# A change to a kernel

A Trainium2 kernel in raw Bass for eight cores. Each change is traced through the code before it is run; then its result is given, and at the end why.

## The inputs

From the reference program:

~~~python
D_MODEL = 1024
BATCH = 1
SEQ = 1024
DEPTH = 1
CHUNK = 64
Q_BLOCK = 128
HEAD_DIM = 64
NORM_EPS = 1e-6
DA_HEADS = 4
DA_QK_WIDTH = DA_HEADS * 2 * HEAD_DIM
DA_V_WIDTH = DA_HEADS * 2 * HEAD_DIM
SW_HEADS = 8
SW_KV_HEADS = 2
SW_WINDOW = 128
SW_PREV_CHUNKS = SW_WINDOW // CHUNK - 1
SW_Q_WIDTH = SW_HEADS * HEAD_DIM
SW_KV_WIDTH = SW_KV_HEADS * HEAD_DIM
SSM_INNER = D_MODEL
SSM_HEAD_DIM = 64
SSM_HEADS = SSM_INNER // SSM_HEAD_DIM
SSM_GROUPS = 2
SSM_STATE = 128
SSM_CONV = 4
SSM_CONV_DIM = SSM_INNER + 2 * SSM_GROUPS * SSM_STATE
MLP_HIDDEN = 4 * D_MODEL
N_BRANCHES = 3
IN_SPLITS = (DA_QK_WIDTH, DA_QK_WIDTH, DA_V_WIDTH,
             SW_Q_WIDTH, SW_KV_WIDTH, SW_KV_WIDTH,
             SSM_INNER, SSM_CONV_DIM, SSM_HEADS,
             N_BRANCHES * D_MODEL)
D_IN_PROJ = sum(IN_SPLITS)
BRANCH_WIDTHS = (DA_V_WIDTH, SW_Q_WIDTH, SSM_INNER)
BRANCH_IN = sum(BRANCH_WIDTHS)
N_ALIBI_HEADS = SW_HEADS + DA_HEADS
SW_SLOPES = ALIBI_SLOPES[:SW_HEADS]
~~~

The reference program's inputs, by name, type and shape, before any split over the cores:

~~~text
x: float32 [1, 1024, 1024]
c: float32 [1, 1024]
ada_w: float32 [1, 1024, 6144]
ada_b: float32 [1, 6144]
norm_mix_g: float32 [1, 1024]
w_in: float32 [1, 1024, 7952]
da_lambda_q1: float32 [1, 64]
da_lambda_k1: float32 [1, 64]
da_lambda_q2: float32 [1, 64]
da_lambda_k2: float32 [1, 64]
da_subln_g: float32 [1, 128]
sw_sinks: float32 [1, 8]
ssm_conv_w: float32 [1, 4, 1536]
ssm_conv_b: float32 [1, 1536]
ssm_dt_bias: float32 [1, 16]
ssm_A_log: float32 [1, 16]
ssm_D: float32 [1, 16]
ssm_norm_g: float32 [1, 1024]
w_branch: float32 [1, 2048, 1024]
w_out: float32 [1, 1024, 1024]
norm_mlp_g: float32 [1, 1024]
w_mlp1: float32 [1, 1024, 4096]
w_mlp2: float32 [1, 4096, 1024]
final_norm_g: float32 [1024]
~~~

## The kernel

This version passes the check below. Parts that the changes do not touch are left out, as marked.

~~~python
from contextlib import ExitStack
import numpy as np
import concourse.bass as bass
from concourse import mybir
F32 = mybir.dt.float32
F32R = mybir.dt.float32r
ALU = mybir.AluOpType
ACT = mybir.ActivationFunctionType
AX = mybir.AxisListType
CORES = 8
P = 128
T = 1024
D = 1024
KT = D // P
# ... lines 15 to 18 left out
HD = 64
# ... lines 20 to 22 left out
GROUPS = 2
GH = 8
HEADS = GROUPS * GH
TAPS = 4
# ... lines 27 to 31 left out
JOB_UNITS = ([("conv0", ["conv0"]), ("conv1", ["conv1"]), ("conv2", ["conv2"]), ("conv3", ["conv3"])]
             + [("z0", [f"z0{i}" for i in range(4)]), ("conv4", ["conv4"]), ("conv5", ["conv5"]),
                ("z1", [f"z1{i}" for i in range(4)]), ("conv6", ["conv6"]), ("conv7", ["conv7"]),
                ("C", ["C0", "C1"]), ("conv8", ["conv8"]), ("conv9", ["conv9"]),
                ("swq", [f"swq{i}" for i in range(4)]), ("swkv", ["swkv0", "swkv1"]), ("q", [f"q{i}" for i in range(4)])]
             + [("turn_swqk", []), ("k0", ["k0"]), ("turn_q", [])]
# ... lines 38 to 56 left out
UNIT = {u: n for n, u in enumerate(UNITS)}
UNITS_OF = {name: [UNIT[u] for u in us] for name, us in JOB_UNITS}
LAST_UNIT = {}
for _j, _name in enumerate(JOBS):
    LAST_UNIT[_name] = max([UNIT[u] for _, us in JOB_UNITS[:_j + 1] for u in us])
N_UNITS = len(UNITS)
RAW = 4
MORE_RAW = 6
RAW_STAGES = [(0, RAW), ((UNIT["gate_a00"] + RAW) // RAW * RAW, RAW + 3)]
RAW_STAGES.append((RAW_STAGES[1][0] + 2 * RAW_STAGES[1][1], RAW + MORE_RAW))
RAW_SLOT, RAW_LOAD = [], []
for _n in range(N_UNITS):
    _from, _count = [stage for stage in RAW_STAGES if stage[0] <= _n][-1]
    RAW_SLOT.append((_n - _from) % _count)
    RAW_LOAD.append(RAW_SLOT.count(RAW_SLOT[-1]))
SPLIT = 5
ADA_SUMS = [(s, h) for s in range(2, 6) for h in range(2)]
ADA_PIECES = 4
ADA_RING = 4
# ... lines 76 to 82 stand in the diff
        return False
    at = n - UNIT["branch_c10"]
    if 0 <= at <= UNIT["branch_b11"] - UNIT["branch_c10"]:
        return at == 0 or at % 2 == 1
    return n < UNIT["gate_c00"] or n % 3 == 0
LO_COUNT = []
_c = {True: 0, False: 0}
for _n in range(N_UNITS):
    _c[lo_on_pool(_n)] += 1
    LO_COUNT.append(_c[lo_on_pool(_n)])
C_GMIX, C_GMLP, C_GSSM = 0, 8, 16
C_ADAB = 24
C_CONV = C_ADAB + MODS
CONV_BLOCKS = 12
C_D = C_CONV + CONV_BLOCKS * (TAPS + 1)
C_SUBLN = C_D + HEADS
C_DTB = C_SUBLN + 1
C_ALOG = C_DTB + HEADS
# ... lines 101 to 103 left out
C_ALL = C_C + KT
K_ID, K_TRI, K_LOW, K_SUM, K_SEL, K_ALL = 0, P, 2 * P, 3 * P, 3 * P + HEADS, 3 * P + HEADS + 1
CHANNEL_TILES = 16
class Steps:
    def __init__(self, eng, sem):
        self.eng, self.sem, self.k = eng, sem, 0
    def mark(self, ins):
        ins.then_inc(self.sem, 1)
        self.k += 1
    def settle(self):
        self.eng.wait_ge(self.sem, self.k)
def build(nc, x_in, x_own_in, mix_in, ada_in, w_in, dt_in, par_in, con_in, da_tab, sw_tab, lam_in, fin_in, out):
    with ExitStack() as ctx:
        def sb(name, shape, dt=F32):
            return ctx.enter_context(nc.sbuf_tensor(name, shape, dt))
        h_hi = sb("h_hi", [P, KT, T], F32R)
        h_lo = sb("h_lo", [P, KT, T], F32R)
        raw = sb("raw", [P, RAW, D])
        w_hi = sb("w_hi", [P, SPLIT, D], F32R)
# ... lines 123 to 128 stand in the diff
        swb = sb("swb", [P, T])
        bias = sb("bias", [P, T])
        qda = sb("qda", [P, DA_HEADS * P])
        b_own = sb("b_own", [P, GROUPS * P])
        c_own = sb("c_own", [P, GROUPS * P])
        con = sb("con", [P, K_ALL])
        par = sb("par", [P, C_ALL])
        negmask = sb("negmask", [P, P])
        ones = sb("ones", [P, P])
        eps = sb("eps", [P, 1])
        w_dt = sb("w_dt_parts", [P, KT, 2, HEADS], F32R)
        mod = sb("mod", [P, MODS])
        a_mix = sb("a_mix", [P, KT])
        a_mlp = sb("a_mlp", [P, KT])
        a_da = sb("a_da", [P, 1])
        rms = sb("rms", [P, 6, KT])
        lam = sb("lam", [P, 8])
        exp_a = sb("exp_a", [P, HEADS])
        negsink = sb("negsink", [P, SW_HEADS])
        mx = sb("mx", [P, 4])
        mxp = sb("mxp", [P, 4])
        sm = sb("sm", [P, 2])
        rc = sb("rc", [P, 2])
        swm = sb("swm", [P, 6, SW_HEADS])
        sums = sb("sums", [P, 8])
        id_ = con[:, K_ID:K_ID + P]
        tri = con[:, K_TRI:K_TRI + P]
        low = con[:, K_LOW:K_LOW + P]
        sum_parts = con[0:2 * HEADS, K_SUM:K_SUM + HEADS]
        group_rows = con[:, K_SEL:K_SEL + 1]
        c_sb = par[:, C_C:C_C + KT]
        valid = par[:, C_VALID:C_VALID + NB]
        dtm = maps[:, 2, :].rearrange("p (n x) -> p n x", n=8)
        ssm_state = bias
        tok, xd, btok = (2, 3), (4, 5), (6, 7)
# ... lines 164 to 176 stand in the diff
        for name in """par_in con_in lam_in wdt_in x_in0 x_in1 x_in2 x_in3 x_in4 x_in5 x_in6 x_in7
            mix_in0 mix_in1 mix_in2 mix_in3 mix_in4 mix_in5 mix_in6 mix_in7 raw_in0 raw_in1 raw_in2 raw_in3
            raw_in4 raw_in5 raw_in6 raw_in7 raw_in8 raw_in9
            ada_in0 ada_in1 ada_in2 ada_in3 sw_tab_in da_tab_in x_own_in fin_in out_saved
            hi_ready lo_pool lo_dve unit_done v_done turn_done acc_free0 acc_free1
            dve_own ready lam_dots lam_exps sq_ready sq_used ms_ready ms_taken root_ready root_inverted root_spread rstd_ready x_scaled root_loaded
            ada_step ada_sum ada_cols mix_fed mix_rows mix_cols mix_taken mix_gain h_hi_ready h_low wdt_split dt_summed dt_saved
            edge_done tap_done b_own_ready turned tok_ready xd_ready state_done state_saved
            dt_done dt_abs dt_exp dt_ready cs_ready cs_exps decay_ready c_ready c_tapped xdo_ready
            csb_ready l_masked l_exp m_ready g_ready ydiag_done yoff_done y_part y_gated y_sq y_root y_ready mod_rest
            sw_scored sw_biased sw_negmax sw_exped sw_weighted sw_turned sw_turned_sb sw_out sw_copied
            scored biased negmax exped weighted da_turned da_turned_sb pv_done
            o_clipped o_sq o_root o_rooted o_ready
            o_hi_c o_hi_b o_hi_a merged merged_turned merged_hi merged_lo
            x1_ready x1_sq x1_ms x1_root x1_norm x1_turned x2_full x2_full_dve x2_hi x2_lo
            hid_ready hid_turned hid_hi hid_lo f_ready f_sq f_ms f_root f_gained f_inverted f_out f_out_act""".split():
            S[name] = ctx.enter_context(nc.semaphore(name))
# ... lines 194 to 228 left out
        def _(sp):
# ... lines 230 to 233 left out
            def ada_piece(p):
# ... lines 235 to 237 left out
                elif slot == ADA_PIECES - 1:
                    sp.wait_ge(S["ada_cols"], p // ADA_PIECES)
                else:
                    sp.wait_ge(S["ada_step"], p - ADA_RING + 2)
                sp.dma_start(ring[:, slot, :], ada_in[p]).then_inc(ada_s[slot], 16)
            sp.dma_start(par[:], par_in).then_inc(S["par_in"], 16)
# ... lines 244 to 258 left out
            due = {LAST_UNIT[name] + RAW + SPLIT - 1: count for name, count in ADA_AFTER.items()}
# ... lines 260 to 282 left out
        def _(pe):
# ... lines 284 to 289 left out
            def columns_job(name, where, moving_ready=None, ks=range(KT)):
                if ks[0] == 0:
                    buffer_free(name)
                for i, n in enumerate(UNITS_OF[name]):
                    split_ready(n)
                    at, start, stop = where(i)
                    pieces = [(c, min(c + HALF, stop)) for c in range(start, stop, HALF)]
                    for k in ks:
# ... lines 298 to 300 left out
                        for t, (wt, h) in enumerate(((w_hi, h_hi), (w_hi, h_lo), (w_lo, h_hi))):
                            for a, z in pieces:
                                mm = pe.matmul(result(name)[:, at + a - start:at + z - start], wt[:, n % SPLIT, w], h[:, k, a:z],
# ... lines 304 to 311 left out
                    n = units[i]
                    split_ready(n)
                    for kk in range(2):
                        k = first + 2 * i + kk
                        if tile_ready is not None:
                            tile_ready(k)
                        w = slice(kk * HALF, (kk + 1) * HALF)
                        for t, (x, wt) in enumerate(((h_hi, w_hi), (h_hi, w_lo), (h_lo, w_hi))):
                            mm = pe.matmul(result(name)[:, 0:HALF], tile_of(x, k), wt[:, n % SPLIT, w],
                                           start=i == 0 and kk == 0 and t == 0, stop=n == units[-1] and kk == 1 and t == 2)
                    mm.then_inc(S["unit_done"], 1)
            def ada_columns(n, dst):
                pe.wait_ge(S["ada_sum"], ADA_PIECES * (n + 1))
                for j in range(4):
                    at = HALF + j * P
                    mm = pe.matmul(dst[:, j:j + 1], ring[:, ADA_RING - 1, at:at + P], ones[:, 0:1], start=True, stop=True)
                mm.then_inc(S["ada_cols"], 1)
# ... lines 329 to 335 stand in the diff
                    pe.wait_ge(mix_s[q % MIX_BUFFERS], 16 * (q // MIX_BUFFERS) + 16)
                    for k in range(KT):
                        g = 32 * (k % MIX_GROUPS)
                        mm = pe.matmul(st[g:g + 32, at:at + P], c_sb[:, k:k + 1].to_broadcast([P, 32]),
                                       mix_buffers[q % MIX_BUFFERS][:, k * P:(k + 1) * P],
                                       start=k < MIX_GROUPS, stop=k >= KT - MIX_GROUPS, tile_position=(0, g))
                    mm.then_inc(S["mix_fed"], 1)
            def mix_turn(j):
                pe.wait_ge(S["mix_rows"], j + 1)
                if j:
                    pe.wait_ge(S["mix_taken"], j)
                for t in range(2):
                    at = (j % 4) * 2 * P + t * P
                    mm = pe.matmul(mix_columns[:, t * KT + j:t * KT + j + 1], xtok[:, at:at + P], group_rows, start=True, stop=True)
                mm.then_inc(S["mix_cols"], 1)
            pe.wait_ge(S["ready"], 2)
            pe.wait_ge(S["sq_used"], KT)
            for c in range(NB):
                mm = pe.matmul(ms[:, c:c + 1], maps[:, 2, c * P:(c + 1) * P], ones[:, 0:1], start=True, stop=True)
# ... lines 355 to 398 left out
                                           x[:, k, a:a + HALF], start=k == 0 and t == 0, stop=k == KT - 1 and t == 1)
                if ks[-1] == KT - 1:
                    mm.then_inc(S["dt_summed"], 1)
            first_half, second_half = range(0, KT // 2), range(KT // 2, KT)
            for k in range(KT):
                if k + 2 < KT:
                    mix_rows(k + 2)
                columns_job("conv0", whole, window_ready, range(k, k + 1))
                if k + 2 < KT:
                    mix_turn(k + 2)
                columns_job("conv1", whole, None, range(k, k + 1))
                dt_window(range(k, k + 1))
            columns_job("conv2", whole, None, first_half)
            pe.wait_ge(S["con_in"], 16)
            pe.wait_ge(S["dt_saved"], 1)
            for c in range(NB):
                mm = pe.matmul(st[:, c * HEADS:(c + 1) * HEADS], area[0:2 * HEADS, 4, c * P:(c + 1) * P], sum_parts,
# ... lines 416 to 422 stand in the diff
            last = (NB - 1) * HEADS
            decays = dtm[:, 0, :]
            pe.matmul(st[:, P:P + last], low, decays[:, 0:last], start=True, stop=False)
            for c in range(NB - 2, 0, -1):
                pe.matmul(st[:, P:P + c * HEADS].rearrange("p (c h) -> p c h", h=HEADS), ones[:],
                          decays[:, c * HEADS:(c + 1) * HEADS].unsqueeze(1).to_broadcast([P, c, HEADS]),
                          start=False, stop=c == 1)
            pe.matmul(st[:, 2 * P:2 * P + HEADS], tri, decays[:, last:last + HEADS], start=True, stop=True
                      ).then_inc(S["cs_ready"], 1)
            columns_job("conv3", whole, None, second_half)
            turn(1)
# ... lines 434 to 463 stand in the diff
            state(6)
            buffer_free("swkv")
            for n in UNITS_OF["swkv"]:
                split_ready(n)
            for c in range(2):
                for k in range(KT):
                    n, w = UNITS_OF["swkv"][k // 4], slice((k % 4) * 2 * P, (k % 4 + 1) * 2 * P)
                    for t, (x, wt) in enumerate(((h_hi, w_hi), (h_hi, w_lo), (h_lo, w_hi))):
# ... lines 472 to 480 stand in the diff
                    mm = pe.transpose(result(name)[:, j * P:(j + 1) * P], src[:, j * P:(j + 1) * P], id_)
                mm.then_inc(S["turn_done"], 1)
            def spread_sums(g):
                if g:
                    pe.wait_ge(S["l_masked"], g)
                else:
                    pe.wait_ge(S["tok_ready"], 10)
                for r in range(GH):
                    h = last + g * GH + r
                    mm = pe.matmul(tr[:, r * P:(r + 1) * P], dtm[:, 0, h:h + 1].to_broadcast([P, P]), tri, start=True, stop=True)
                mm.then_inc(S["csb_ready"], 1)
            def y_diagonal(g):
                pe.wait_ge(S["m_ready"], g + 1)
                pe.wait_ge(S["l_masked"], 2)
                pe.wait_ge(S["xdo_ready"], 1)
                for r in range(GH):
                    h = g * GH + r
                    mm = pe.matmul(tr[:, h * HD:(h + 1) * HD], area[:, 4 + g, r * P:(r + 1) * P],
                                   area[:, 6, h * HD:(h + 1) * HD], start=True, stop=True)
                mm.then_inc(S["ydiag_done"], 1)
            def y_state(g):
                if g:
                    pe.wait_ge(S["y_part"], 1)
                else:
                    pe.wait_ge(S["state_saved"], 2)
                pe.matmul(st0, c_own[:, g * P:(g + 1) * P], ssm_state[:, g * HALF:(g + 1) * HALF], start=True, stop=True
                          ).then_inc(S["yoff_done"], 1)
            spread_sums(0)
            buffer_free("turn_swqk")
            pe.wait_ge(*freed("swq"))
            pe.wait_ge(*freed("swkv"))
            for j in range(6):
                src = qda[:, j * P:(j + 1) * P] if j < 4 else area[:, 1, j * P:(j + 1) * P]
                mm = pe.transpose(result("turn_swqk")[:, j * P:(j + 1) * P], src, id_)
            mm.then_inc(S["turn_done"], 1)
            columns_job("k0", whole)
# ... lines 517 to 523 stand in the diff
                own = slice(g * P, (g + 1) * P)
                mm = pe.matmul(ms[:, own], b_own[:, own], c_own[:, own], start=True, stop=True)
            mm.then_inc(S["g_ready"], 1)
            rows_job("gate_c0", own_tokens)
            columns_job("k1", whole)
            y_diagonal(0)
# ... lines 530 to 535 stand in the diff
                pe.wait_ge(*freed("turn_swqk"))
                pe.wait_ge(S["y_part"], 4)
                for i in range(4):
                    g, j = i // 2, 2 * r + i % 2
                    rows = slice(g * HD, (g + 1) * HD)
                    mm = pe.matmul((tr, st)[r][:, i * 2 * P:(i + 1) * 2 * P], swb[rows, j * P:(j + 1) * P],
                                   swb[rows, HALF:HALF + 2 * P], start=True, stop=True)
                mm.then_inc(S["sw_scored"], 1)
            def sw_turn(r):
                pe.wait_ge(S["sw_weighted"], r + 1)
                if r:
                    pe.wait_ge(S["sw_turned_sb"], r)
                for j in range(8):
                    mm = pe.transpose(tr[:, j * P:(j + 1) * P], maps[:, r, j * P:(j + 1) * P], id_)
                mm.then_inc(S["sw_turned"], 1)
            def sw_attend(r):
                pe.wait_ge(S["sw_turned_sb"], r + 1)
                pe.wait_ge(S["sw_biased"], 2)
                for i in range(4):
                    g, j = i // 2, 2 * r + i % 2
                    s = 2 * j + g
                    for c in range(2):
                        at = HALF + (2 + c) * P + g * HD
                        mm = pe.matmul(st0[:, s * HD:(s + 1) * HD], area[:, 6 + r, (2 * i + c) * P:(2 * i + c + 1) * P],
                                       swb[:, at:at + HD], start=c == 0, stop=c == 1)
# ... lines 561 to 595 left out
            def spread_job(name, at):
                buffer_free(name)
                for k in range(KT):
                    mm = pe.matmul(result(name)[:, k * P:(k + 1) * P], mod[:, at + k:at + k + 1].to_broadcast([P, P]), id_,
# ... lines 600 to 604 left out
                if h:
                    pe.wait_ge(S["da_turned_sb"], h)
                for j in range(NB):
                    mm = pe.transpose(tr[:, j * P:(j + 1) * P], softmax_map[h][:, j * P:(j + 1) * P], id_)
                mm.then_inc(S["da_turned"], 1)
            def da_attend(h):
                pe.wait_ge(S["da_turned_sb"], h + 1)
                pe.wait_ge(S["biased"], 2 * DA_HEADS - 1)
                pe.wait_ge(*freed("v2"))
                pe.wait_ge(*freed("v3"))
                wt = maps_turned[h]
                for j in range(NB):
                    at = (j % 2) * HALF + h * P
                    mm = pe.matmul(st0[:, h * P:(h + 1) * P], wt[:, j * P:(j + 1) * P], area[:, 4 + j // 2, at:at + P],
                                   start=j == 0, stop=j == NB - 1)
                mm.then_inc(S["pv_done"], 1)
            def both(hi, lo, count):
                pe.wait_ge(S[hi], count)
# ... lines 623 to 629 stand in the diff
            pe.wait_ge(S["y_ready"], 2)
            turn_job("turn_y", 8, ybuf)
            values(1)
            sw_turn(1)
            sw_attend(0)
            sw_attend(1)
            rows_job("gate_b1", own_tokens)
            da_scores(0)
            turn_job("turn_sw", 4, swb)
            values(2)
            da_scores(1)
            values(3)
            da_scores(2)
            rows_job("gate_a0", own_tokens, part=range(0, 2))
            da_turn(0)
            rows_job("gate_a0", own_tokens, part=range(2, 4))
            da_scores(3)
            rows_job("gate_a1", own_tokens, part=range(0, 1))
# ... lines 648 to 692 left out
            def hidden_turn(j):
# ... lines 694 to 699 left out
                for i in range(4):
                    at = (j % 2) * HALF + i * P
                    mm = pe.transpose(tr[:, at:at + P], ring[:, 0, at:at + P], id_)
# ... lines 703 to 715 left out
        def _(act):
# ... lines 717 to 762 left out
            def window_hi(k):
                act.wait_ge(S["x_scaled"], k + 1)
                act.activation(h_hi[:, k, :], area[:, k, :], ACT.Identity, bias=mod[:, k:k + 1]).then_inc(S["h_hi_ready"], 1)
# ... lines 766 to 774 left out
            def conv_par(i, n):
                at = C_CONV + i * (TAPS + 1) + n
                return par[:, at:at + 1]
# ... lines 778 to 787 left out
            def silu(i):
                act.wait_ge(S["turned"], i + 1)
                if i < GROUPS:
                    act.activation(area[:, btok[i], :], tr[:], ACT.Silu).then_inc(S["tok_ready"], 1)
                else:
                    j = i - GROUPS
# ... lines 794 to 811 left out
            act.activation(exp_a[:], par[:, C_ALOG:C_ALOG + HEADS], ACT.Exp).then_inc(S["dt_exp"], 1)
# ... lines 813 to 835 left out
            hi_to("C")
            act.wait_ge(S["edge_done"], 9)
            for g in range(GROUPS):
                act.activation(c_own[:, g * P:(g + 1) * P], result("C")[:, g * CW + TAPS:(g + 1) * CW], ACT.Identity,
# ... lines 840 to 844 left out
            act.wait_ge(*freed("C"))
            for g in range(GROUPS):
# ... lines 847 to 852 left out
            rows = result("swkv")[:, 0:HALF].rearrange("p (c a) -> p c a", c=2)
            blocks_of = lambda ap: ap.rearrange("p (c a) -> p c a", c=2)
            act.activation(blocks_of(area[:, 1, HALF:HALF + 2 * P]), rows[:, :, 0:P], ACT.Copy)
            act.activation(blocks_of(swb[:, HALF + 2 * P:T]), rows[:, :, P:2 * P], ACT.Copy).then_inc(freed("swkv")[0], 1)
            take("q", area[:, 1, 0:HALF], HALF, ACT.Copy)
            save_state(1)
            def decay_within(g):
                act.wait_ge(S["l_masked"], g + 1)
                for r in range(GH):
                    h = g * GH + r
                    tile = area[:, 4 + g, r * P:(r + 1) * P]
                    last = act.activation(tile, tile, ACT.Exp, bias=dtm[:, 6, HEADS + h:HEADS + h + 1])
                last.then_inc(S["l_exp"], 1)
            decay_within(0)
            take("turn_swqk", swb[:, 0:HALF + 2 * P], HALF + 2 * P, ACT.Copy)
            take("k0", area[:, 0, :], T, ACT.Copy)
            decay_within(1)
# ... lines 870 to 876 stand in the diff
            take("k2", area[:, 2, :], T, ACT.Copy)
            gate("b", 0)
            hi_to("k3")
            act.wait_ge(S["y_gated"], 2)
            for g in range(GROUPS):
                cols = slice(g * HALF, (g + 1) * HALF)
                act.activation(area[:, 6, cols], ybuf[:, cols], ACT.Square, accum_out=sums[:, g:g + 1]).then_inc(S["y_sq"], 1)
            act.wait_ge(S["y_sq"], GROUPS)
            root(sums[:, 2:4], sums[:, 0:2], HALF, S["y_root"])
            act.dma_start(bias[:], da_tab[0]).then_inc(S["da_tab_in"], 16)
            take("k3", area[:, 3, :], T, ACT.Copy)
            def sw_exp(r):
                act.wait_ge(S["sw_negmax"], r + 1)
                for i in range(4):
                    s = 4 * r + i
                    p = maps[:, r, i * 2 * P:(i + 1) * 2 * P]
                    act.activation(p, p, ACT.Exp, bias=swm[:, 1, s:s + 1], scale=SCALE, accum_out=swm[:, 3, s:s + 1])
# ... lines 894 to 897 left out
            def turned_y():
                act.wait_ge(*job_done("turn_y"))
                for j in range(8):
                    act.activation(o_tile(h_hi, 8 + j), result("turn_y")[:, j * P:(j + 1) * P], ACT.Identity,
                                   scale=par[:, C_GSSM + j:C_GSSM + j + 1]).then_inc(S["o_hi_c"], 1)
# ... lines 903 to 972 left out
            act.dma_start(ring[:, 1, :], fin_in).then_inc(S["fin_in"], 16)
# ... lines 974 to 986 left out
            for n in range(2):
                x2_hi(n)
                act.wait_ge(S["x1_turned"], 2)
                for k in (4 + 2 * n, 5 + 2 * n):
                    blk = slice(k * P, (k + 1) * P)
                    step = act.activation(area[:, 5, blk], result("turn_x1")[:, blk], ACT.Identity, bias=mod[:, 24 + k:25 + k],
                                          scale=a_mlp[:, k:k + 1])
# ... lines 994 to 999 left out
            for j in range(8):
                take(f"up{j}", ring[:, 0, (j % 2) * HALF:(j % 2 + 1) * HALF], HALF, ACT.Relu)
# ... lines 1002 to 1019 left out
        def _(dve):
            own = Steps(dve, S["dve_own"])
            tt, stt, ts = dve.tensor_tensor, dve.scalar_tensor_tensor, dve.tensor_scalar
# ... lines 1023 to 1038 left out
            own.mark(ts(a_da[:], par[:, C_SUBLN:C_SUBLN + 1], DA_OUT, None, ALU.mult))
            own.mark(ts(negsink[:], par[:, C_SINK:C_SINK + SW_HEADS], -1.0, None, ALU.mult))
            for k in range(KT):
# ... lines 1042 to 1044 left out
                else:
                    dve.wait_ge(S["sq_used"], k)
                    tt(maps[:, 2, :], maps[:, 2, :], maps[:, k % 2, :], ALU.add).then_inc(S["sq_used"], 1)
# ... lines 1048 to 1054 left out
            dve.tensor_copy(rms[:, 0, :], ms[:, 0:NB]).then_inc(S["ms_taken"], 1)
# ... lines 1056 to 1058 left out
            own.mark(ts(negmask[:], tri, -1.0, -NEG, ALU.add, ALU.mult))
            summed = [0]
            def ada_sum(piece, loaded, i, before, start=0):
# ... lines 1062 to 1065 left out
                else:
                    dve.wait_ge(S["ada_sum"], summed[0])
                    stt(out=first, in0=first, scalar=c_sb[:, 2 * i:2 * i + 1], in1=before[:, HALF:T],
                        op0=ALU.mult, op1=ALU.add).then_inc(S["ada_step"], 1)
                dve.wait_ge(S["ada_step"], summed[0] + 1)
                stt(out=second, in0=second, scalar=c_sb[:, 2 * i + 1:2 * i + 2], in1=first, op0=ALU.mult, op1=ALU.add
                    ).then_inc(S["ada_sum"], 1)
                summed[0] += 1
            def ada_piece(p):
                slot = p % ADA_RING
                ada_sum(ring[:, slot], (ada_s[slot], 16 * (p // ADA_RING) + 16), p % ADA_PIECES, ring[:, (p - 1) % ADA_RING])
            piece = [0]
            def ada_after(name):
                for _ in range(ADA_AFTER[name]):
                    ada_piece(piece[0])
                    piece[0] += 1
            def mix_gain(j):
                tiles = lambda ap: ap.rearrange("p (a b) -> p a b", a=2)[:, :, j:j + 1]
                dve.wait_ge(S["mix_cols"], j + 1)
                tt(tiles(mod[:, 0:2 * KT]), tiles(mix_columns), tiles(par[:, C_ADAB:C_ADAB + 2 * KT]), ALU.add
                   ).then_inc(S["mix_taken"], 1)
                dve.wait_ge(S["mix_taken"], j + 1)
                stt(out=a_mix[:, j:j + 1], in0=mod[:, KT + j:KT + j + 1], scalar=1.0, in1=par[:, C_GMIX + j:C_GMIX + j + 1],
                    op0=ALU.add, op1=ALU.mult).then_inc(S["mix_gain"], 1)
            def x_scaled(k):
                dve.wait_ge(S["mix_gain"], k + 1)
                stt(out=area[:, k, :], in0=area[:, k, :], scalar=a_mix[:, k:k + 1], in1=rstd, op0=ALU.mult, op1=ALU.mult
                    ).then_inc(S["x_scaled"], 1)
            def h_low(k):
                dve.wait_ge(S["h_hi_ready"], k + 1)
                stt(out=h_lo[:, k, :], in0=area[:, k, :], scalar=mod[:, k:k + 1], in1=h_hi[:, k, :].bitcast(F32),
                    op0=ALU.add, op1=ALU.subtract).then_inc(S["h_low"], 1)
# ... lines 1098 to 1111 left out
            for q in range(2):
                v = ybuf[:, 2 * q * HD:2 * (q + 1) * HD]
                dve.tensor_tensor_reduce(ybuf[:, (4 + q) * HD:(5 + q) * HD], v[:, 0:HD], v[:, HD:2 * HD], 1.0, 0.0,
                                         ALU.mult, ALU.add, lam[:, q:q + 1]).then_inc(S["lam_dots"], 1)
            def conv_par(i, n):
                at = C_CONV + i * (TAPS + 1) + n
                return par[:, at:at + 1]
            def conv(i):
# ... lines 1120 to 1126 left out
                for s in range(1, TAPS):
                    step = stt(out=dst[:, s:T], in0=psum[:, 0:T - s], scalar=conv_par(i, TAPS - 1 - s), in1=dst[:, s:T],
                               op0=ALU.mult, op1=ALU.add)
# ... lines 1130 to 1143 left out
            ada_after("conv1")
            heads = lambda ap: of(ap, HEADS)
            dve.wait_ge(S["dt_done"], 1)
            own.mark(tt(heads(dtm[:, 3, :]), heads(st[:, 0:P]),
                        par[:, C_DTB:C_DTB + HEADS].unsqueeze(1).to_broadcast([P, NB, HEADS]), ALU.add))
            own.settle()
            stt(out=dtm[:, 1, :], in0=dtm[:, 3, :], scalar=-1.0, in1=dtm[:, 3, :], op0=ALU.mult, op1=ALU.max
# ... lines 1151 to 1154 left out
            own.mark(ts(lam[:, 5:6], lam[:, 4:5], -LAM_INIT, None, ALU.add))
            dve.wait_ge(S["dt_exp"], 1)
            e_, s_, s2, q_ = (dtm[:, n, :] for n in (2, 4, 6, 7))
            own.mark(ts(q_, e_, 2.0, None, ALU.add))
# ... lines 1159 to 1166 left out
            for odd in (13, 11, 9, 7, 5, 3):
                own.settle()
                own.mark(stt(out=q_, in0=q_, scalar=1.0 / odd, in1=s2, op0=ALU.add, op1=ALU.mult))
            own.settle()
            own.mark(stt(out=q_, in0=q_, scalar=1.0, in1=s_, op0=ALU.add, op1=ALU.mult))
            own.mark(ts(dtm[:, 3, :], dtm[:, 3, :], 0.0, None, ALU.max))
            own.settle()
            own.mark(stt(out=q_, in0=q_, scalar=2.0, in1=dtm[:, 3, :], op0=ALU.mult, op1=ALU.add))
# ... lines 1175 to 1178 left out
            stt(out=heads(dtm[:, 0, :]), in0=heads(dt_), scalar=-1.0, in1=exp_a[:].unsqueeze(1).to_broadcast([P, NB, HEADS]),
                op0=ALU.mult, op1=ALU.mult).then_inc(S["dt_ready"], 1)
            conv(2)
            ada_after("conv2")
# ... lines 1183 to 1188 left out
            ada_after("conv3")
            conv(4)
            dt_x(1)
            ada_after("conv4")
            conv(5)
            dt_x(2)
            ada_after("conv5")
            dt_x(3)
            conv(6)
            ada_after("conv6")
            conv(7)
            dt_x(4)
            ada_after("conv7")
            dve.wait_ge(*job_done("C"))
            c_psum = of(result("C")[:, 0:GROUPS * CW], CW)
            edge = c_psum[:, :, 0:TAPS]
            tt(edge, edge, valid[:, NB - 2:NB - 1].unsqueeze(2).to_broadcast([P, GROUPS, TAPS]), ALU.mult
               ).then_inc(S["edge_done"], 1)
            dve.wait_ge(S["c_tapped"], GROUPS)
            for s in range(1, TAPS):
                for g in range(GROUPS):
                    dst = c_own[:, g * P:(g + 1) * P]
                    step = stt(out=dst, in0=c_psum[:, g, TAPS - s:CW - s], scalar=conv_par(10 + g, TAPS - 1 - s), in1=dst,
                               op0=ALU.mult, op1=ALU.add)
                    if s < TAPS - 1 or g == 0:
                        own.mark(step)
                if s < TAPS - 1:
                    own.settle()
            step.then_inc(freed("C")[0], 1)
            dt_x(5)
            ada_after("C")
            conv(8)
            ada_after("conv8")
            conv(9)
            dt_x(6)
            ada_after("conv9")
            dt_x(7)
            dve.wait_ge(S["tok_ready"], 10)
            dve.wait_ge(S["state_done"], 4)
            tt(of(area[:, 6, :], HD), of(xtok[:], HD), dtm[:, 4, last:last + HEADS].unsqueeze(2).to_broadcast([P, HEADS, HD]),
# ... lines 1229 to 1239 stand in the diff
                tt(of(area[:, 4 + g, :], P), of(tr[:], P), negmask[:].unsqueeze(1).to_broadcast([P, GH, P]), ALU.add
                   ).then_inc(S["l_masked"], 1)
            def weigh_decays(g):
                dve.wait_ge(S["l_exp"], g + 1)
                dve.wait_ge(S["g_ready"], 1)
                tt(of(area[:, 4 + g, :], P), of(area[:, 4 + g, :], P),
                   ms[:, g * P:(g + 1) * P].unsqueeze(1).to_broadcast([P, GH, P]), ALU.mult).then_inc(S["m_ready"], 1)
            def gather_y(g):
                cols = slice(g * HALF, (g + 1) * HALF)
                y = area[:, 7, cols]
                dve.wait_ge(S["yoff_done"], g + 1)
                tt(of(y, HD), of(st0, HD), dtm[:, 6, g * GH:(g + 1) * GH].unsqueeze(2).to_broadcast([P, GH, HD]), ALU.mult
                   ).then_inc(S["y_part"], 1)
                dve.wait_ge(S["ydiag_done"], g + 1)
                dve.wait_ge(S["y_part"], 2 * g + 1)
                tt(y, y, tr[:, cols], ALU.add).then_inc(S["y_part"], 1)
                dve.wait_ge(S["y_part"], 2 * g + 2)
                own.mark(tt(y, y, xtok[:, cols], ALU.add))
                own.settle()
                tt(ybuf[:, cols], ybuf[:, cols], y, ALU.mult).then_inc(S["y_gated"], 1)
            mask_sums(0)
            lo_to("q")
            mask_sums(1)
            lo_to("k0")
# ... lines 1264 to 1272 stand in the diff
            own.settle()
            for g in range(GROUPS):
                cols = slice(g * HALF, (g + 1) * HALF)
                ts(ybuf[:, cols], ybuf[:, cols], sums[:, 4 + g:5 + g], None, ALU.mult).then_inc(S["y_ready"], 1)
            def sw_soften(r):
                now = slice(4 * r, 4 * r + 4)
                dve.wait_ge(S["sw_scored"], r + 1)
                dve.wait_ge(S["sw_tab_in"], 16)
                tt(maps[:, r, :], (tr, st)[r][:], maps[:, r, :], ALU.add).then_inc(S["sw_biased"], 1)
                dve.wait_ge(S["sw_biased"], r + 1)
                own.mark(dve.tensor_reduce(swm[:, 0, now], of(maps[:, r, :], 2 * P), AX.X, ALU.max))
                own.settle()
                own.mark(stt(out=swm[:, 1, now], in0=swm[:, 0, now], scalar=-SCALE, in1=negsink[:, now], op0=ALU.mult,
                             op1=ALU.min))
                own.settle()
                tt(swm[:, 2, now], swm[:, 1, now], negsink[:, now], ALU.subtract).then_inc(S["sw_negmax"], 1)
            def sw_weigh(r):
                now = slice(4 * r, 4 * r + 4)
                dve.wait_ge(S["sw_exped"], r + 1)
                own.mark(tt(swm[:, 5, now], swm[:, 3, now], swm[:, 4, now], ALU.add))
                own.settle()
                own.mark(dve.reciprocal(swm[:, 5, now], swm[:, 5, now]))
                own.settle()
# ... lines 1296 to 1301 stand in the diff
            sw_weigh(1)
            def turned_y():
                for j in range(8):
                    dve.wait_ge(S["o_hi_c"], 4 * (j // 4) + 4)
                    step = stt(out=o_tile(h_lo, 8 + j), in0=result("turn_y")[:, j * P:(j + 1) * P],
                               scalar=par[:, C_GSSM + j:C_GSSM + j + 1], in1=o_tile(h_hi, 8 + j).bitcast(F32),
                               op0=ALU.mult, op1=ALU.subtract)
                step.then_inc(freed("turn_y")[0], 1)
            pairs = lambda ap: ap.rearrange("p (a c) -> p a c", a=2)
            def turned_sw():
                dve.wait_ge(S["o_hi_b"], 1)
                tt(h_lo[:, 2:4, 0:2 * P], pairs(result("turn_sw")[:, 0:HALF]), h_hi[:, 2:4, 0:2 * P].bitcast(F32), ALU.subtract
                   ).then_inc(freed("turn_sw")[0], 1)
            def da_bias(h, m):
                col = 2 * (h % 2) + m
                p = softmax_map[h] if m == 0 else xtok[:]
                dve.wait_ge(S["scored"], 2 * h + m + 1)
                dve.tensor_tensor_reduce(p, (st, tr)[m][:], bias[:], SCALE, NEG, ALU.add, ALU.max, mxp[:, col:col + 1]
# ... lines 1320 to 1326 left out
            def da_weigh(h, biased=False):
# ... lines 1328 to 1334 left out
                stt(out=softmax_map[h], in0=softmax_map[h], scalar=rc[:, 0:1], in1=xtok[:], op0=ALU.mult, op1=ALU.add
                    ).then_inc(S["weighted"], 1)
                dve.wait_ge(S["weighted"], h + 1)
            def gated(b, h):
                name, cols = f"branch_{b}{h}", slice(h * HALF, (h + 1) * HALF)
                gate = branch_gate[b][:, cols]
# ... lines 1341 to 1346 left out
                if b != "c":
                    step = tt(merged, branch_gate["c"][:, cols] if b == "b" else merged, gate, ALU.add)
# ... lines 1349 to 1375 left out
            own.mark(dve.tensor_reduce(rms[:, 0:2, 0:DA_HEADS], bias[:].rearrange("p (a h e) -> p a h e", a=2, e=P), AX.X, ALU.add))
# ... lines 1377 to 1380 left out
            own.mark(ts(few, big, -1.0, 1.0, ALU.mult, ALU.add))
            own.mark(tt(sq2, sq2, big, ALU.mult))
            own.settle()
            own.mark(stt(out=fac, in0=big, scalar=2.0 ** -30, in1=few, op0=ALU.mult, op1=ALU.add))
# ... lines 1385 to 1388 left out
            tt(s1, few, sq2, ALU.add).then_inc(S["o_root"], 1)
# ... lines 1390 to 1402 left out
            stt(out=h_lo[:, 0:2, 0:2 * P], in0=pairs(result("turn_da")[:, 0:HALF]), scalar=a_da[:, 0:1],
# ... lines 1404 to 1415 left out
            def residual(name, h, gate_rows, spare, signal):
# ... lines 1417 to 1420 left out
                tt(residual_rows[:, cols], residual_rows[:, cols], spare[:, cols], ALU.add).then_inc(signal, 1)
            dve.wait_ge(*freed("rows_mix"))
            dve.wait_ge(S["x_own_in"], 16)
            def first_mean(sum_, squared, signal):
                dve.wait_ge(squared, 1)
                ts(sums[:, 2:3], sum_, 1.0 / D, EPS, ALU.mult, ALU.add).then_inc(signal, 1)
# ... lines 1427 to 1438 left out
            for k in range(4):
                blk = slice(k * P, (k + 1) * P)
                step = ts(area[:, 5, blk], result("turn_x1")[:, blk], a_mlp[:, k:k + 1], mod[:, 24 + k:25 + k], ALU.mult, ALU.add)
# ... lines 1442 to 1454 left out
            for j in range(8):
# ... lines 1456 to 1458 left out
                tt(ring[:, 0, cols], ring[:, 0, cols], ring[:, 0, cols], ALU.mult).then_inc(S["hid_ready"], 1)
# ... lines 1460 to 1470 left out
            tt(area[:, 3, 0:HALF], residual_rows[:, 0:HALF], ring[:, 1, 0:HALF], ALU.mult).then_inc(S["f_gained"], 1)
# ... lines 1472 to 1476 left out
            stt(out=area[:, 3, HALF:T], in0=residual_rows[:, HALF:T], scalar=sums[:, 4:5], in1=ring[:, 1, HALF:T],
# ... lines 1478 to 1486 left out
def shape_constants(core):
# ... lines 1488 to 1495 left out
    first = (CORES - 1 - core) * P
# ... lines 1497 to 1510 left out
def kernel(**inputs):
    import concourse.bacc as bacc
# ... lines 1513 to 1517 left out
    at = 3 * HALF
    sw_q, sw_kv = w[:, at:at + 512], w[:, at + 512:at + 768]
    at += 768
    z, xs = w[:, at:at + 1024], w[:, at + 1024:at + 2048]
    bs, cs = w[:, at + 2048:at + 2304], w[:, at + 2304:at + 2560]
    at += 2560
    w_dt = w[:, at:at + HEADS]
    gates = dict(zip("abc", (w[:, at + HEADS + D * i:at + HEADS + D * (i + 1)] for i in range(3))))
# ... lines 1526 to 1533 left out
    put("C", blocks(cs))
# ... lines 1535 to 1540 left out
    for h in range(2):
# ... lines 1542 to 1544 left out
        for b in "abc":
            put(f"gate_{b}{h}", halves(gates[b])[h])
# ... lines 1547 to 1553 left out
    lam_v = np.concatenate([every(a[f"da_lambda_{n}"][0]) for n in ("q1", "k1", "q2", "k2")], 1)
    ada = a["ada_w"][0]
    ada_rest = np.concatenate([panels(ada[:, s * D + h * HALF:s * D + (h + 1) * HALF]) for s, h in ADA_SUMS])
    by_cols = lambda s, j: ada[:, s * D + j * P:s * D + (j + 1) * P].reshape(KT, P, P).transpose(1, 0, 2).reshape(P, D)
    mix = np.stack([by_cols(s, j) for j in range(KT) for s in range(2)])
    shared = {
        "mix_pieces": mix,
        "ada_pieces": ada_rest,
        "w_stream": stream,
        "w_dt": w_dt.reshape(KT, P, HEADS).transpose(1, 0, 2).reshape(P, KT * HEADS),
        "lambda_vectors": lam_v,
        "final_g": every(a["final_norm_g"]),
    }
    x = a["x"][0]
    maps = []
    for core in range(CORES):
        con, da_tab, sw_tab, valid = shape_constants(core)
        window = np.concatenate([np.zeros((T - (core + 1) * P, D), x.dtype), x[:(core + 1) * P]], 0)
        par = np.concatenate([
            cols(a["norm_mix_g"][0]), cols(a["norm_mlp_g"][0]), cols(a["ssm_norm_g"][0]), cols(a["ada_b"][0]),
            conv.transpose(1, 0, 2).reshape(P, CONV_BLOCKS * (TAPS + 1)), every(a["ssm_D"][0]), cols(a["da_subln_g"][0]),
            every(a["ssm_dt_bias"][0]), every(a["ssm_A_log"][0]), every(a["sw_sinks"][0][SW_ORDER]), valid,
            cols(a["c"][0])], 1)
# ... lines 1577 to 1583 stand in the diff
    out = nc.dram_tensor("out", [P, D], F32, kind="ExternalOutput").ap()
    build(nc, *aps, out)
    r = run(nc, maps, core_ids=list(range(CORES)))
    return np.concatenate([r.results[core]["out"] for core in range(CORES)], 0)[None]
~~~

## The check

Each version is built for the chip and then run in the instruction-level simulator with its race detector on. The run must end, and the outputs must be finite and agree with the reference within bounds. A version can fail by a data race, a semaphore race, a deadlock, NaN or inf, wrong values, a read of memory that it has not written, or a refusal by the build. The simulator fills memory that was never written with NaN and refuses most reads of bytes that still belong to an earlier tile.

## Change 1, to the kernel above

~~~diff
--- before.py
+++ after.py
@@ -76,7 +76,8 @@
 MIX_PIECES = 2 * KT
 MIX_BUFFERS = 8
 MIX_GROUPS = 4
-ADA_AFTER = {"conv1": 4, "conv2": 3, "conv3": 4, "conv4": 3, "conv5": 4, "conv6": 3, "conv7": 3, "C": 2, "conv8": 3, "conv9": 3}
+ADA_AFTER = {"conv1": 4, "conv2": 2, "conv3": 3, "conv4": 2, "conv5": 3, "conv6": 2, "conv7": 2, "C": 2, "conv8": 2, "conv9": 2,
+             "k0": 2, "gate_c0": 2, "k1": 2, "gate_c1": 2}
 MODS = 6 * KT
 def lo_on_pool(n):
     if n < 2:
@@ -123,6 +124,7 @@
         w_lo = sb("w_lo", [P, SPLIT, D], F32R)
         area = sb("area", [P, 8, T])
         ring = sb("ring", [P, ADA_RING, T])
+        gates = sb("gates", [P, 3, T])
         maps = sb("maps", [P, 3, T])
         ybuf = sb("ybuf", [P, T])
         xtok = sb("xtok", [P, T])
@@ -164,13 +166,14 @@
         raw_units = [raw[:, n] for n in range(RAW)] + [area[:, 0], area[:, 1], area[:, 2], swb[:], maps[:, 0], maps[:, 1]]
         residual_rows, gate_mix_rows, gate_mlp_rows = area[:, 6, :], area[:, 7, :], ybuf[:]
         softmax_map = [ring[:, 0], maps[:, 0], maps[:, 1], maps[:, 2]]
-        branch_gate = {"c": ring[:, 1], "b": ring[:, 2], "a": ring[:, 3]}
+        branch_gate = {"c": gates[:, 0], "b": gates[:, 1], "a": gates[:, 2]}
         maps_turned = [ybuf, swb, bias, xtok]
         acc = [ctx.enter_context(nc.psum_tensor(f"acc{i}", [P, T], F32)) for i in range(2)]
         tr = ctx.enter_context(nc.psum_tensor("tr", [P, T], F32))
         st = ctx.enter_context(nc.psum_tensor("st", [P, T], F32))
         st0, ms = st[:, 0:HALF], st[:, HALF:T]
-        mix_columns = ms[:, MODS:MODS + 2 * KT]
+        mix_columns = ms[:, 3 * P:3 * P + 2 * KT]
+        mod_columns = ms[:, 2 * P:2 * P + MODS]
         rstd = maps[:, 0, :]
         mix_buffers = [swb[:], bias[:], raw[:, 2], raw[:, 3]] + [ring[:, n] for n in range(ADA_RING)]
         S = {}
@@ -329,7 +332,7 @@
             def ada_rest(n):
                 section, half = ADA_SUMS[n]
                 at = section * KT + half * 4
-                ada_columns(n, ms[:, at:at + 4])
+                ada_columns(n, mod_columns[:, at:at + 4])
             def mix_rows(j):
                 for t in range(2):
                     q, at = 2 * j + t, (j % 2) * 2 * P + t * P
@@ -416,7 +419,6 @@
                                start=True, stop=True)
             mm.then_inc(S["dt_done"], 1)
             columns_job("conv2", whole, None, second_half)
-            ada_rest(0)
             turn(0)
             columns_job("conv3", whole, None, first_half)
             pe.wait_ge(S["dt_ready"], 1)
@@ -434,30 +436,28 @@
             rows_job("z0", own_tokens)
             turn(2)
             columns_job("conv4", whole)
-            ada_rest(1)
+            ada_rest(0)
             turn(3)
             state(0)
             columns_job("conv5", whole)
-            ada_rest(2)
             turn(4)
             state(1)
             rows_job("z1", own_tokens)
             turn(5)
             state(2)
             columns_job("conv6", whole)
-            ada_rest(3)
+            ada_rest(1)
             state(3)
             columns_job("conv7", whole)
-            ada_rest(4)
             turn(6)
             columns_job("C", lambda i: (i * CW, OWN - TAPS, T))
             turn(7)
             state(4)
             columns_job("conv8", whole)
-            ada_rest(5)
+            ada_rest(2)
             state(5)
             columns_job("conv9", whole)
-            ada_rest(6)
+            ada_rest(3)
             turn(8)
             rows_job("swq", own_tokens)
             turn(9)
@@ -472,9 +472,10 @@
                         mm = pe.matmul(result("swkv")[:, c * 2 * P:(c + 1) * 2 * P], x[:, k, OWN - P + c * P:OWN + c * P],
                                        wt[:, n % SPLIT, w], start=k == 0 and t == 0, stop=k == KT - 1 and t == 2)
             mm.then_inc(S["unit_done"], 2)
-            ada_rest(7)
+            ada_rest(4)
             rows_job("q", own_tokens)
             state(7)
+            ada_rest(5)
             def turn_job(name, tiles, src):
                 buffer_free(name)
                 for j in range(tiles):
@@ -517,7 +518,6 @@
             spread_sums(1)
             pe.wait_ge(*freed("q"))
             turn_job("turn_q", 4, area[:, 1, :])
-            pe.wait_ge(S["mod_rest"], 1)
             pe.wait_ge(S["c_ready"], 2)
             pe.wait_ge(S["b_own_ready"], 2)
             for g in range(GROUPS):
@@ -530,6 +530,8 @@
             y_state(0)
             rows_job("gate_c1", own_tokens)
             columns_job("k2", whole)
+            pe.wait_ge(S["m_ready"], GROUPS)
+            ada_rest(6)
             y_diagonal(1)
             y_state(1)
             def sw_scores(r):
@@ -623,7 +625,9 @@
                 pe.wait_ge(S[lo], count)
             rows_job("gate_b0", own_tokens)
             columns_job("k3", whole)
+            ada_rest(7)
             sw_scores(0)
+            pe.wait_ge(S["mod_rest"], 1)
             sw_scores(1)
             values(0)
             sw_turn(0)
@@ -870,7 +874,6 @@
             take("turn_q", qda[:], HALF, ACT.Copy)
             def gate(b, h):
                 take(f"gate_{b}{h}", branch_gate[b][:, h * HALF:(h + 1) * HALF], HALF, ACT.Sigmoid)
-            act.wait_ge(S["ada_cols"], len(ADA_SUMS))
             gate("c", 0)
             take("k1", area[:, 1, :], T, ACT.Copy)
             gate("c", 1)
@@ -1229,11 +1232,6 @@
                ALU.mult).then_inc(S["xdo_ready"], 1)
             own.mark(tt(of(xtok[:], HD), of(xtok[:], HD), par[:, C_D:C_D + HEADS].unsqueeze(2).to_broadcast([P, HEADS, HD]),
                         ALU.mult))
-            dve.wait_ge(S["ada_cols"], len(ADA_SUMS))
-            tt(mod[:, 2 * KT:MODS], ms[:, 2 * KT:MODS], par[:, C_ADAB + 2 * KT:C_ADAB + MODS], ALU.add
-               ).then_inc(S["mod_rest"], 1)
-            dve.wait_ge(S["mod_rest"], 1)
-            own.mark(stt(out=a_mlp[:], in0=mod[:, 32:40], scalar=1.0, in1=par[:, C_GMLP:C_GMLP + 8], op0=ALU.add, op1=ALU.mult))
             def mask_sums(g):
                 dve.wait_ge(S["csb_ready"], g + 1)
                 dve.wait_ge(S["state_done"], 8)
@@ -1264,9 +1262,13 @@
             weigh_decays(0)
             weigh_decays(1)
             lo_to("k1")
+            ada_after("k0")
             gather_y(0)
+            ada_after("gate_c0")
             lo_to("k2")
+            ada_after("k1")
             gather_y(1)
+            ada_after("gate_c1")
             lo_to("gate_b0")
             dve.wait_ge(S["y_root"], 1)
             own.mark(dve.reciprocal(sums[:, 4:6], sums[:, 2:4]))
@@ -1296,6 +1298,11 @@
                 p = of(maps[:, r, :], 2 * P)
                 tt(p, p, swm[:, 5, now].unsqueeze(2).to_broadcast([P, 4, 2 * P]), ALU.mult).then_inc(S["sw_weighted"], 1)
             lo_to("k3")
+            dve.wait_ge(S["ada_cols"], len(ADA_SUMS))
+            tt(mod[:, 2 * KT:MODS], mod_columns[:, 2 * KT:MODS], par[:, C_ADAB + 2 * KT:C_ADAB + MODS], ALU.add
+               ).then_inc(S["mod_rest"], 1)
+            dve.wait_ge(S["mod_rest"], 1)
+            own.mark(stt(out=a_mlp[:], in0=mod[:, 32:40], scalar=1.0, in1=par[:, C_GMLP:C_GMLP + 8], op0=ALU.add, op1=ALU.mult))
             sw_soften(0)
             sw_soften(1)
             sw_weigh(0)
@@ -1577,7 +1584,7 @@
         mine = {"x_t": window.T.reshape(KT, P, T), "x_own": x[core * P:(core + 1) * P], "params": par,
                 "constants": con, "da_bias": da_tab, "sw_bias": sw_tab}
         maps.append({k: np.ascontiguousarray(v) for k, v in {**mine, **shared}.items()})
-    nc = bacc.Bacc("TRN2", target_bir_lowering=False, num_devices=CORES)
+    nc = bacc.Bacc("TRN2", target_bir_lowering=False, num_devices=CORES, dynamic_dma_scratch_size=1024)
     names = ("x_t", "x_own", "mix_pieces", "ada_pieces", "w_stream", "w_dt", "params", "constants", "da_bias", "sw_bias",
              "lambda_vectors", "final_g")
     aps = [nc.dram_tensor(n, maps[0][n].shape, F32, kind="ExternalInput").ap() for n in names]
~~~

### Trace

1. Hunks in diff order.
- `ADA_AFTER`: new counts, with four new names, `k0`, `gate_c0`, `k1`, `gate_c1`.
- `gates = sb("gates", [P, 3, T])`: 12 KiB per partition; `branch_gate` moves from `ring[:, 1..3]` to it.
- `mix_columns` moves to `ms[:, 384:400]`; new `mod_columns` is `ms[:, 256:304]`; `ada_rest` writes there.
- PE: `ada_rest(0..7)` move later: after conv4, conv6, conv8, conv9, swkv, `state(7)`, k2, k3. Waits on `m_ready` and `mod_rest` are added, and one `mod_rest` wait moves.
- ACT: the `ada_cols` wait before `gate("c", 0)` goes.
- DVE: the `mod_rest` block moves behind `lo_to("k3")`; four `ada_after` calls are added.
- Build: `dynamic_dma_scratch_size=1024`.

2. Counts. 4+2+3+2+3+2+2+2+2+2 = 24, plus 4·2 = 32. `ADA_SUMS` has 8 entries of 4 pieces, 32. The totals agree.

3. Space. Large tensors: h_hi 32, h_lo 32, raw 16, w_hi 20, w_lo 20, area 32, ring 16, gates 12, maps 12, ybuf, xtok, swb and bias 4 each, qda 2, b_own 1, c_own 1: 212 KiB. con is 401·4 = 1604 bytes, w_dt 1024, negmask and ones 512 each, par about 820 (some of its offsets are left out), and the small ones under 1 KiB: a total near 217.3 KiB. The Trainium skill's SBUF page gives 224 KiB active with 16 KiB of descriptor scratch normally reserved, hence 208. With the scratch cut to 1 KiB the limit would be about 223 KiB, which leaves more than 5 KiB. It fits, if that argument counts bytes per partition.

4. PSUM columns. `ms` is the second bank of `st`. The G products use columns 0..255, `mod_columns` 256..303, `mix_columns` 384..399: disjoint. Each column matmul has `start=True, stop=True`, so a cleared written-bit costs nothing, because nothing accumulates across them. `ada_rest(6)` shares the bank with the DVE's read in `weigh_decays`; `pe.wait_ge(S["m_ready"], GROUPS)` stands in front of it. `sw_scores(1)` overwrites `st` whole, and the added `pe.wait_ge(S["mod_rest"], 1)` covers the DVE's read of `mod_columns`. Both questions close.

5. Gates. Does ACT still need the removed `ada_cols` wait? It protected `ring[:, 1..3]` from the sigmoid writes; the destination is now `gates`, which no ada piece uses. Not needed there.

6. Ring protocol. From piece 4 on, SP issues piece p behind a wait: for slot 3, `sp.wait_ge(S["ada_cols"], p // ADA_PIECES)`; for the others `ada_step >= p - 2`. The DVE takes the piece with `(ada_s[slot], 16 * (p // ADA_RING) + 16)`. So piece 4n+3 can land only after `ada_rest(0..n-1)` have run on PE, each of which increments `ada_cols` once.

7. DVE pieces by job: conv1 0-3; conv2 4, 5; conv3 6-8; conv4 9, 10; conv5 11-13; conv6 14, 15; conv7 16, 17; C 18, 19; and so on to gate_c1 30, 31.

8. First trip, piece 7. It needs `ada_cols >= 1`, that is `ada_rest(0)`, after conv4 on PE. The DVE blocks in `ada_after("conv3")`. Does conv4 on PE need anything the DVE does later? The two accumulators are `acc0` and `acc1`; conv4 can take conv3's, drained by `conv(3)` before that call, while z0 fills and drains beside it. `ada_rest(0)` needs `ada_sum >= 4`, met at conv1. It proceeds.

9. Next, piece 11, in `ada_after("conv5")`. It needs `ada_cols >= 2`: `ada_rest(1)`, after conv6 on PE. Before it stand `turn(5)`, `state(2)` and `conv6`. `dt_x(2)` and `conv(5)` precede the blocked call, and conv6 can take the buffer that `conv(5)` drained. `ada_sum >= 8` is met at conv3. This passes too, narrowly; it relies on `state(2)` asking for no more than `dt_x(2)`, and that function is left out.

10. Middle trip, piece 15, in `ada_after("conv6")`. 15 % 4 = 3, so SP waits for `ada_cols >= 15 // 4 = 3`: `ada_rest(2)` too. In the new order PE runs `ada_rest(1)`, `state(3)`, conv7, `turn(6)`, C, `turn(7)`, `state(4)`, conv8, and only then `ada_rest(2)`.

11. Can PE reach that point while the DVE waits for piece 15? The DVE order is `conv(6)`, `ada_after("conv6")`, `conv(7)`, `dt_x(4)`, `ada_after("conv7")`, then the C taps with `step.then_inc(freed("C")[0], 1)`. Every drain of conv7 and C therefore stands behind the blocked call. conv7 and C fill the two accumulators (C can take conv6's). conv8 must then reuse conv7's or C's, and `buffer_free(name)` waits for it.

12. Does the exact buffer choice matter, since `result` and `buffer_free` are left out? `acc` has two tensors of `[P, T]`, and a whole-window job fills T columns. Whichever is chosen for conv8, its last reader is the DVE behind `ada_after("conv6")`. Moreover `state(4)` in front of conv8 needs the scaled block from `dt_x(4)`, also behind it. Several edges close the same cycle.

13. Could another engine free it? `conv(i)` on the DVE reads `psum[:, 0:T - s]` for its taps, so conv7's buffer stays busy until the DVE runs them. The added `ada_cols` increments come only from `ada_columns` on PE. Nothing else raises that count.

14. Comparison with the old order: cumulative 4, 7, 11, 14, 18 put piece 15 in conv5's share, and old `ada_rest(2)` came directly after conv5 on PE, before conv7. The old code had no such loop; the change moved the consumer by one job and the producer by several.

15. SP then stands on the same wait in its queue, so later raw loads stop as well. The remaining hunks (pieces 16-31, the late `mod_rest`) are never reached.

16. Weighing. The cycle is DVE piece 15 → SP `ada_cols >= 3` → PE `ada_rest(2)` → conv8's buffer → DVE `conv(7)`, and it holds on every schedule. The lesser risk is the build's view of the scratch argument. The forecast is a deadlock.

Verdict before the run: it deadlocks (chance of passing: 5 in 100).

### Result

The version deadlocked.

~~~text
DeadlockException: Deadlock detected!
simulate(): machine quiescent with 17 timeline(s) still parked — deadlock:
  core 0 I-1541: parked on SemWait { wait: SyncWait { sync_type: semaphore, id: 146, ant_name: Some("acc_free1"), wait_mode: sem_ge_imm, wait_value: Some(5), wait_reg: None }, receive_overhead_ns: 12 }
  core 0 I-165: parked on SemWait { wait: SyncWait { sync_type: semaphore, id: 163, ant_name: Some("ada_cols"), wait_mode: sem_ge_imm, wait_value: Some(3), wait_reg: None }, receive_overhead_ns: 0 }
  core 0 I-3779: parked on SemWait { wait: SyncWait { sync_type: semaphore, id: 174, ant_name: Some("edge_done"), wait_mode: sem_ge_imm, wait_value: Some(8), wait_reg: None }, receive_overhead_ns: 4 }
  core 0 I-4710: parked on SemWait { wait: SyncWait { sync_type: semaphore, id: 133, ant_name: Some("ada_in3"), wait_mode: sem_ge_imm, wait_value: Some(64), wait_reg: None }, receive_overhead_ns: 11 }
  core 0 I-502: parked on SemWait { wait: SyncWait { sync_type: semaphore, id: 139, ant_name: Some("hi_ready"), wait_mode: sem_ge_imm, wait_value: Some(21), wait_reg: None }, receive_overhead_ns: 35 }
[cut]
~~~

## Trying a fix

Steps 10 to 12 found it. `ada_in3` at 64 is the DVE at piece 15; `ada_cols` at 3 is SP; `acc_free1` at 5 and `edge_done` at 8 both await `conv(7)`. `ada_rest(2)` must come earlier; the next two sums move likewise. The message is cut.

~~~diff
--- before.py
+++ after.py
@@ -450,4 +450,5 @@
             state(3)
             columns_job("conv7", whole)
+            ada_rest(2)
             turn(6)
             columns_job("C", lambda i: (i * CW, OWN - TAPS, T))
@@ -455,8 +456,8 @@
             state(4)
             columns_job("conv8", whole)
-            ada_rest(2)
+            ada_rest(3)
             state(5)
             columns_job("conv9", whole)
-            ada_rest(3)
+            ada_rest(4)
             turn(8)
             rows_job("swq", own_tokens)
@@ -473,5 +474,4 @@
                                        wt[:, n % SPLIT, w], start=k == 0 and t == 0, stop=k == KT - 1 and t == 2)
             mm.then_inc(S["unit_done"], 2)
-            ada_rest(4)
             rows_job("q", own_tokens)
             state(7)
~~~

`ada_rest(2)` needs 12 sums, complete in conv5's share, and follows conv7, whose buffer z1 left. Pieces 19 and 23 then find `ada_cols` at 4 and 5 after conv8 and conv9. Pieces 27 and 31 use the unchanged `ada_rest(5)` and `ada_rest(6)`. All eight sums still run once, with no new space. The remaining risk is what the deadlock hid: SP's left-out load order for the four late shares, and races around the late `mod_rest`. A pass is likely. Chance of passing: 80 in 100.

The patched version passed the check.

The run confirms that the cycle at piece 15 is gone and that the late shares complete; it was not run on a chip. The patch cures the fault and keeps the respread. It gives up part of the later placing of three sums. No run shows that `ada_rest(3)` and `ada_rest(4)` had to move.

"must come earlier" is too strong: counts in `ADA_AFTER` could put piece 15 in a later share. Assigning `acc_free1` and `edge_done` to `conv(7)`, and "whose buffer z1 left", guessed at left-out lines.

## Why change 1 failed

The rule comes from the code: each engine's queue runs in order, so a release may not stand behind work that needs what the blocked engine does next. Before the change `ada_rest(2)` directly followed conv5, in whose share piece 15 fell, so the release needed no later drain.

A chip would hang too (not run): the Trainium skill's page on debugging hangs lists unsatisfiable semaphore waits as a cause.

The trace in hindsight. The forecast was right, and by the real cause. Steps 10 to 12 decided it.

Step 1 is false in "Waits on `m_ready` and `mod_rest` are added, and one `mod_rest` wait moves": one `mod_rest` wait is removed and one added, which is the move itself; only the `m_ready` wait is new.

The failing run settles steps 8 and 9, since pieces 7 and 11 were taken, and step 3, since the build accepted the space. The patched version also ran pieces 16 to 31 and the late `mod_rest`, which step 15 had left unreached. Steps 9 and 12 rested on the left-out `state`, `result` and `buffer_free`; whether PE stood before or past `state(4)` stays open.

To carry over. When a change moves the matmul that releases a ring slot or respreads the pieces over jobs, compute for each piece that waits on that release which job's share blocks on it, and check that nothing PE must do before the release needs a drain or any other result that the blocked engine gives only after that piece.
